# A change to a kernel

A Trainium2 kernel in raw Bass. Each change is traced through the code before it is run; then its result is given, and at the end why.

## The inputs

From the reference program:

~~~python
D_MODEL = 1024
BATCH = 1
SEQ = 256
DEPTH = 2
D_MIX = D_MODEL
HEAD_DIM = 64
A_HEADS = 6
A_DIM = A_HEADS * HEAD_DIM
IDX_HEADS = 4
IDX_DIM = 64
TOPK_MAX = 256
Q_BLOCK = 128
B_HEADS = 6
B_DK = 64
B_DV = 64
B_DIM = B_HEADS * B_DV
HGRN_CHUNK = 64
C_GROUPS = 4
C_DIM = D_MIX - A_DIM - B_DIM
C_GROUP_DIM = C_DIM // C_GROUPS
C_CHUNK = 128
ROPE_THETA = 10000.0
F_DENSE = 2816
N_EXPERTS = 8
TOP_K = 2
F_EXPERT = 3584
N_DENSE = (DEPTH + 1) // 2
N_MOE = DEPTH // 2
EPS = 1e-6
IN_WIDTHS = (A_DIM, HEAD_DIM, HEAD_DIM, IDX_HEADS * IDX_DIM, IDX_DIM, IDX_HEADS, B_HEADS * B_DK, B_HEADS * B_DK, B_HEADS * B_DV, B_HEADS * B_DV, 2 * C_DIM)
IN_DIM = sum(IN_WIDTHS)
N_HEADS = 16
HEAD_DIM_2 = D_MODEL // N_HEADS
HD = N_HEADS * HEAD_DIM_2
ROT_DIM = HEAD_DIM_2 // 4
ROPE_THETA_2 = 500000.0
N_KV_GROUPS = 2
HEADS_PER_GROUP = N_HEADS // N_KV_GROUPS
CMP_LEN = 32
CMP_STRIDE = 16
CMP_HIDDEN = 256
SLC_LEN = 64
SLC_TOPK = 16
WIN = 512
D_FF = 2816
CONV_W = 3
RMS_EPS = 1e-6
def setup_inputs(seed=0):
    out = dict(first_inputs(seed))
    for name, value in second_inputs(seed + 1).items():
        if name != "x":
            out[name + "_2"] = value
    return out
def setup_inputs(seed=0):
    import zlib
    import numpy as np
    out = dict(_drawn_inputs(seed))
    spreads = {}
    factors = {'hgrn_out_norm': 5.776,
     'gmlp_vnorm_g': 6.969,
     'gmlp_vnorm_b': 5.397,
     'gmlp_b_s': 8.0,
     'a_norm_2': 4.771,
     'a_b_f_2': 2.905,
     'a_q_gain_2': 8.0,
     'a_k_gain_2': 7.431,
     'kv_norm_2': 8.0,
     'kc_pe_2': 8.0,
     'vc_pe_2': 62.87,
     'kc_gain_2': 22.422,
     'ks_gain_2': 8.0,
     'kw_gain_2': 8.0,
     'b_norm_2': 8.0,
     'b_b_gate_2': 47.689,
     'b_q_gain_2': 8.0,
     'f_norm_2': 2.732,
     'f_conv_b_2': 5.722}
    for name, (base, spread) in spreads.items():
        noise = np.random.default_rng([zlib.crc32(name.encode()), seed]).standard_normal(out[name].shape)
        drawn = base * np.exp(spread * noise) if base else spread * noise
        out[name] = __import__('jax').numpy.asarray(drawn.astype(out[name].dtype))
    for name, factor in factors.items():
        out[name] = (out[name] * factor).astype(out[name].dtype)
    return out
~~~

## The kernel

This version passes the check below. Parts that the changes do not touch are left out, as marked.

~~~python
from contextlib import ExitStack, contextmanager
import numpy as np
import concourse.bass as bass
from concourse import mybir
F32 = mybir.dt.float32
F32R = mybir.dt.float32r
I32 = mybir.dt.int32
U32 = mybir.dt.uint32
ALU = mybir.AluOpType
ACT = mybir.ActivationFunctionType
AX = mybir.AxisListType
P = 128
D = 1024
KC = D // P
T = 256
TB = T // P
HD = 64
# ... lines 18 to 22 left out
B_HEADS = 6
BD = B_HEADS * HD
# ... lines 25 to 39 left out
LEVELS = 7
AQ, AK, AV, IQ, IK, IW, BQ, BF, BI, BG, CU = 0, 384, 448, 512, 768, 832, 836, 1220, 1604, 1988, 2372
C_ID = 0
# ... lines 43 to 48 left out
C_IOTA = C_INV2 + 8
C_E = C_IOTA + P
C_LM = C_E + (LEVELS + 2) * P
C_END = C_LM + LEVELS * P
AT = [0, P]
def constants():
# ... lines 55 to 69 left out
    for level in range(LEVELS):
# ... lines 71 to 76 left out
        same = p // (2 * m) == f // (2 * m)
        c[:, C_LM + level * P:C_LM + (level + 1) * P] = same & right & (p % (2 * m) < m)
    c[:, C_E + LEVELS * P:C_E + (LEVELS + 1) * P] = p > f
    c[:, C_E + (LEVELS + 1) * P:C_E + (LEVELS + 2) * P] = p <= f
# ... lines 81 to 89 left out
    def got(self, sem, k=1):
        self.waited[sem] = self.waited.get(sem, 0) + k
        return self._value(self.waited[sem], sem)
    def sent(self, sem, k=1):
        self.signalled[sem] = self.signalled.get(sem, 0) + k
        return self._value(self.signalled[sem], sem)
    @contextmanager
    def loop(self, n, rates):
        before = (dict(self.waited), dict(self.signalled))
# ... lines 99 to 107 left out
def build(nc, a, consts, out):
    with ExitStack() as ctx:
        def semaphore(name):
            return ctx.enter_context(nc.semaphore(name))
# ... lines 112 to 154 left out
        heads_tr = semaphore("heads_tr")
        heads_sb = semaphore("heads_sb")
# ... lines 157 to 176 left out
        decay_sum = semaphore("decay_sum")
        decay = semaphore("decay")
# ... lines 179 to 204 left out
        y_free = semaphore("y_free")
        act_ready = semaphore("act_ready")
        cond_tr = semaphore("cond_tr")
        cond_cols = semaphore("cond_cols")
        heads_ready = semaphore("heads_ready")
        idx_scores = semaphore("idx_scores")
# ... lines 211 to 216 stand in the diff
        spatial = semaphore("spatial")
        router_logits = semaphore("router_logits")
        fa_logf_ready = semaphore("fa_logf_ready")
        fa_cumsum = semaphore("fa_cumsum")
        dup_ready = semaphore("dup_ready")
        blk_lo = semaphore("blk_lo")
        cmp_out = semaphore("cmp_out")
        kc_normed = semaphore("kc_normed")
        dve_step = semaphore("dve_step")
# ... lines 226 to 238 left out
        with nc.sbuf_tensor("raw", [P, RAW, SLOT], F32) as raw:
# ... lines 240 to 242 left out
        xT_hi = sb("xT_hi", [P, KC, T], F32R)
        xT_lo = sb("xT_lo", [P, KC, T], F32R)
        aT_hi = sb("aT_hi", [P, NT, T], F32R)
        aT_lo = sb("aT_lo", [P, NT, T], F32R)
        X = sb("X", [P, TB, D])
        Zf = sb("Z", [P, TB * FA_DIM])
        mix = sb("mix", [P, TB, D])
        const = sb("const", [P, C_END])
# ... lines 251 to 253 left out
        ps = ctx.enter_context(nc.psum_tensor("ps", [P, 8, 512], F32))
        ident = const[:, C_ID:C_ID + P]
        ones = const[:, C_M01 + P:C_M01 + 2 * P]
# ... lines 257 to 261 left out
        class Cut:
            def __init__(self, t, at=0):
                self.t, self.at = t, at
            def __call__(self, size_, rows=P, **dims):
                s = self.t[0:rows, self.at:self.at + size_]
                self.at += size_
                assert self.at <= self.t.shape[1], self.at
# ... lines 269 to 283 left out
        posi = small[:, sm.at:sm.at + 3].bitcast(I32)
        sm.at += 3
        top8 = sm(8)
        top_i = small[:, sm.at:sm.at + 8].bitcast(U32)
        sm.at += 8
# ... lines 289 to 295 left out
        overflow = small[:, sm.at:sm.at + 1].bitcast(I32)
        sm.at += 1
# ... lines 298 to 303 left out
        ar = Cut(arena)
        mod = ar(3 * D, m=3)
        a1 = ar.at
        attP = ar(1024)
        attT = ar(1024)
        rope_t = [ar(224) for _ in range(4)]
        headsT = ar(12 * T, n=12)
        idx_rel = ar(1024)
        idx_acc = ar(256)
# ... lines 313 to 320 stand in the diff
        h_t1 = Cut(arena, a1 + 3072)(768, b=2)
        h_t2 = Cut(arena, a1 + 3840)(768, b=2)
        h_kk = Cut(arena, a1 + 4608)(768, b=2)
        h_lb = Cut(arena, a1 + 6144)(768, b=2)
        h_t3 = Cut(arena, a1 + 5376)(768, b=2)
        h_O = Cut(arena, a1)(768, b=2)
        h_sq = Cut(arena, a1 + 768)(768, b=2)
        h_sg = Cut(arena, a1 + 1536)(768, b=2)
        ar.at = a1 + 3072
# ... lines 330 to 333 left out
        ar.at = 0
        kvT = ar(4 * T, n=4, rows=HD)
# ... lines 336 to 338 left out
        b2 = ar.at
# ... lines 340 to 344 left out
        ar.at = b2 + 2048
# ... lines 346 to 349 left out
        ar.at = b2
# ... lines 351 to 354 left out
        ar.at = b2
# ... lines 356 to 358 left out
        peT = ar(16)
        blk32 = ar(480, l=16)
        hidT = ar(60, c=2)
        w2c = ar(256)
        kc_n = ar(128, rows=N_CMP, g=2)
        kc_t = ar(128, rows=N_CMP, g=2)
# ... lines 365 to 370 stand in the diff
        act_f = ar(1024)
        conv_end = b2 + 176 + 512 + 2048
        if conv_end > a1:
            act_g = Cut(arena, conv_end)(1024)
            act_f = Cut(arena, conv_end + 1024)(1024)
        em = Cut(arena, conv_end)
# ... lines 377 to 382 left out
        lb_rows = Cut(arena, a1 + 6912)(768, b=2)
# ... lines 384 to 390 left out
        def rows(w, c0, nk, f0, nf):
            return w[c0 * P:(c0 + nk) * P, f0:f0 + nf].rearrange("(k p) f -> p k f", p=P)
# ... lines 393 to 436 left out
        def _(sp):
# ... lines 438 to 440 left out
            def load(src, nk, nf):
# ... lines 442 to 445 left out
                dst = raw[:, r, 0:nk * nf].rearrange("p (k f) -> p k f", k=nk)
                sp.dma_start(dst, src).then_inc(raw_full[r], 16)
# ... lines 448 to 475 left out
            for name in ORDER:
                if name in SL:
                    for nk, nf, src in SL[name]:
                        load(src, nk, nf)
# ... lines 480 to 503 left out
        def _(pool):
            counts = Counts(pool)
            got, sent = counts.got, counts.sent
            def load(dst, src, sem, **how):
                pool.dma_start(dst, src, **how).then_inc(sem, 16)
# ... lines 509 to 569 left out
        def _(act):
# ... lines 571 to 573 left out
            def split():
# ... lines 575 to 579 left out
                act.activation(w_hi[:, k % HI, 0:LEN[k]], raw[:, r, 0:LEN[k]], ACT.Copy).then_inc(w_hi_ready, 1)
# ... lines 581 to 586 left out
            def experts(to, base):
# ... lines 588 to 592 left out
                def act_high():
                    act.wait_ge(to.act_tr, got(to.act_tr))
                    act.activation(aT_hi[:, :, 0:P], ps[:, 2, :].rearrange("p (j t) -> p j t", j=NT),
                                   ACT.Copy).then_inc(to.act_hi, 1)
                def gathered_high(e):
                    x0 = e % 2 * P
                    act.wait_ge(to.gathered, got(to.gathered))
                    for k in range(2):
                        act.activation(xT_hi[:, 4 * k:4 * k + 4, x0:x0 + P],
                                       ps[:, 6 + k, :].rearrange("p (c t) -> p c t", c=4),
                                       ACT.Copy).then_inc(to.xg_hi_ready, 1)
                def back_columns():
                    act.wait_ge(to.back_tr, got(to.back_tr))
                    act.activation(backT, ps[:, 3, 0:T], ACT.Copy).then_inc(to.back_sb, 1)
                def expert_rows(k):
                    act.wait_ge(w_used, k + 1)
                    act.activation(e_out.rearrange("p (k n) -> p k n", k=2), ps[:, 4:6, :],
                                   ACT.Copy).then_inc(to.out_sb, 1)
# ... lines 611 to 631 left out
            def to_columns():
                for k in range(4):
                    act.wait_ge(tr_psum, got(tr_psum))
                    act.activation(xT_hi[:, 2 * k:2 * k + 2, :],
                                             ps[:, k, :].rearrange("p (k t) -> p k t", k=2), ACT.Copy).then_inc(xT_hi_ready, 1)
            def square_sums(src):
                for b in range(TB):
                    act.activation(H[:, b, :], src[:, b, :], ACT.Square, accum_out=sumsq[:, b:b + 1]).then_inc(sumsq_ready, 1)
# ... lines 640 to 648 left out
            def attend(bufs, T_, sizes):
                def exps(i):
                    nh, W = sizes[i]
                    act.wait_ge(att_centred, got(att_centred))
                    for h in range(nh):
                        s = bufs[i % 2][:, h * 256:h * 256 + W]
                        last = act.activation(s, s, ACT.Exp, bias=negmax[:, i % 2, h:h + 1],
# ... lines 656 to 658 left out
                for i, (nh, W) in enumerate(sizes):
                    if i + 1 < len(sizes):
                        exps(i + 1)
                    kw = min(W, P)
                    n_cols = nh * ((W + P - 1) // P) * P
                    act.wait_ge(att_tr, got(att_tr))
                    for k in range((n_cols + 511) // 512):
                        w = min(512, n_cols - 512 * k)
                        last = act.activation(T_[0:kw, 512 * k:512 * k + w], ps[0:kw, 6 + k, 0:w], ACT.Copy)
                    last.then_inc(att_trcopied, 1)
            def copy_heads(dst, banks, rows_):
                act.wait_ge(heads_tr, got(heads_tr))
                for k, (bank, w) in enumerate(banks):
                    act.activation(dst[0:rows_, 512 * k:512 * k + w], ps[0:rows_, bank, 0:w], ACT.Copy).then_inc(heads_sb, 1)
# ... lines 673 to 676 left out
            def group(base, nt, conv):
                nsl = 2 if nt == NT else 1
                upto(base + 2 * nsl - 1 + HI - 1)
                for j in range(nt):
                    if conv:
                        act.wait_ge(conv_done, got(conv_done))
                        g = cgate[:, j * T:(j + 1) * T]
                    else:
                        act.wait_ge(up_done, got(up_done))
                        g = ps[:, j, 0:T]
                    act.activation(act_g[:, j * T:(j + 1) * T], g, ACT.Silu).then_inc(silu_done, 1)
                    act.wait_ge(act_prod, got(act_prod))
                    act.activation(aT_hi[:, j, :], act_f[:, j * T:(j + 1) * T], ACT.Copy).then_inc(act_hi, 1)
# ... lines 690 to 698 left out
            def cond_columns():
                act.wait_ge(cond_ready, got(cond_ready))
                act.activation(xT_hi[:, 0:4, :].rearrange("p a (b m) -> p (a b) m", b=2),
                                         condT.unsqueeze(2).to_broadcast([P, KC, P]), ACT.Copy).then_inc(cond_hi, 1)
            for l in range(2):
# ... lines 704 to 709 left out
                if l:
                    act.wait_ge(lb_diff, got(lb_diff))
                    act.activation(h_t2[:, :, :], lb_rows, ACT.Exp).then_inc(lb_exp, 1)
# ... lines 713 to 715 left out
                act.activation(h_t1, h_t1, ACT.Exp, scale=-1.0).then_inc(lf_exp, 1)
# ... lines 717 to 719 left out
                if l:
                    act.wait_ge(lf_abs, got(lf_abs))
                    act.activation(h_t1, h_t1, ACT.Exp, scale=-1.0).then_inc(lf_exp, 1)
                    act.wait_ge(lf_exp, sent(lf_exp))
                    act.wait_ge(lf_one, got(lf_one))
                    act.activation(h_t1, h_t1, ACT.Ln).then_inc(lf_ln, 1)
                    act.activation(h_t3[:, 0, :], h_lb[:, 1, :], ACT.Exp).then_inc(lb_comp, 1)
# ... lines 727 to 740 stand in the diff
                act.wait_ge(gelu_uv, sent(gelu_uv))
                root(stat_a[:, 0:12])
                act.wait_ge(ws_tr, got(ws_tr))
                act.activation(wsT.rearrange("p g n -> p (g n)"), ps[:, 0, :], ACT.Copy).then_inc(ws_sb, 1)
                act.activation(bsT, ps[:, 1, 0:4], ACT.Copy).then_inc(ws_sb, 1)
                root(stat_b[:, 0:2])
# ... lines 747 to 753 left out
                else:
                    for b in range(TB):
                        act.wait_ge(gate_diff, got(gate_diff))
                        act.activation(ew[:, 1:2], ew[:, 0:1], ACT.Exp).then_inc(gate_exp, 1)
# ... lines 758 to 779 left out
            act.activation(stat_b, stat_b, ACT.Exp, scale=-1.0).then_inc(lf_exp, 1)
# ... lines 781 to 784 left out
            for hb in range(4):
                act.wait_ge(heads_tr, got(heads_tr))
                for dst, bank in ((qTb, 0), (kTb, 4)):
                    for k in range(2):
                        act.activation(dst[0:66, 512 * k:512 * k + 512], ps[0:66, bank + k, :], ACT.Copy).then_inc(heads_sb, 1)
# ... lines 790 to 792 left out
            def conv_layer(name):
                act.wait_ge(conv_tr, got(conv_tr))
                act.activation(convT, ps[:, 7, 0:176], ACT.Copy).then_inc(conv_sb, 1)
# ... lines 796 to 802 left out
            for n_ in "kv":
                act.wait_ge(raw_tr, got(raw_tr))
                act.activation(rawT, ps[:, 2, :], ACT.Copy).then_inc(raw_sb, 1)
                act.activation(peT, ps[:, 3, 0:16], ACT.Copy).then_inc(raw_sb, 1)
                act.wait_ge(blk_ready, got(blk_ready))
                act.activation(xT_hi[:, 0:2, :].rearrange("p a t -> p (a t)")[:, 0:480],
                                         blk32.rearrange("p l n -> p (l n)"), ACT.Copy).then_inc(blk_hi, 1)
# ... lines 810 to 814 left out
                if n_ == "k":
                    root(stat_a[0:N_CMP, 0:2])
                    act.wait_ge(kc_tr, got(kc_tr))
                    act.activation(kcT[:, :, 0:N_CMP],
                                             ps[0:HD, 7, 0:32].rearrange("p (g n) -> p g n", g=2)[:, :, 0:N_CMP],
                                             ACT.Copy).then_inc(kc_sb, 1)
# ... lines 821 to 826 left out
            for hb in range(4):
                copy_heads(nqT, [(0, 512), (1, 512)], HD)
                attend(nsa_bufs, attT2, [(4, W) for b in range(TB) for W in (N_CMP, (b + 1) * P, (b + 1) * P)])
# ... lines 830 to 833 left out
        def _(pe):
# ... lines 835 to 871 left out
            def to_columns(src):
# ... lines 873 to 880 left out
            def attend(bufs, T_, parts):
                def scores(i):
                    q, k, v, nh, W = parts[i]
# ... lines 884 to 888 left out
                for i, (q, k, v, nh, W) in enumerate(parts):
# ... lines 890 to 898 left out
                    for h in range(nh):
                        for c in range(nch):
                            u = h * nch + c
                            at = h * 256 + c * P
# ... lines 903 to 952 left out
            def experts(to):
                def rows_slot(e, bank, part):
                    x0 = e % 2 * P
                    hi, lo = slot(4)
                    for k in range(4):
                        c = 4 * part + k
                        last = three(ps[:, bank, :], xT_hi[:, c, x0:x0 + P], xT_lo[:, c, x0:x0 + P], hi[:, k, :],
                                     lo[:, k, :], c == 0, c == KC - 1)
                    last.then_inc(w_used, 1)
                def hidden_columns():
                    pe.wait_ge(to.act_rows, got(to.act_rows))
                    for j in range(NT):
                        last = pe.transpose(ps[:, 2, j * P:(j + 1) * P], e_act[:, j * P:(j + 1) * P], ident)
# ... lines 966 to 986 left out
                def back_columns():
                    for b in range(TB):
                        last = pe.transpose(ps[:, 3, b * P:(b + 1) * P], back[:, b, :], ident)
# ... lines 990 to 1031 left out
            pe.transpose(ps[:, 7, 0:KC], cond_rows, ident[0:KC, 0:KC]).then_inc(cond_tr, 1)
            for l in range(2):
# ... lines 1034 to 1040 left out
                for col in [AQ + HD * h for h in range(A_HEADS)] + [AK] + [IQ + HD * h for h in range(IDX_HEADS)] + [IK]:
                    for b in range(TB):
                        last = pe.transpose(ps[0:HD, u // 4, (u % 4) * P:(u % 4 + 1) * P], z[:, b, col:col + HD], ident)
                        u += 1
                last.then_inc(heads_tr, 1)
                pe.wait_ge(heads_sb, got(heads_sb, 6))
                for b in range(TB):
                    W = (b + 1) * P
                    for h in range(IDX_HEADS):
                        last = pe.matmul(ps[:, 2 * b + h // 2, (h % 2) * 256:(h % 2) * 256 + W],
                                         headsT[0:HD, 7 + h, b * P:(b + 1) * P], headsT[0:HD, 11, 0:W],
                                         start=True, stop=True)
                    last.then_inc(idx_scores, 1)
                pe.wait_ge(idx_taken, got(idx_taken))
                attend(att_bufs, attT, [
                    (lambda h, b=b, hb=hb: headsT[0:HD, 3 * hb + h, b * P:(b + 1) * P],
                     lambda h, b=b: headsT[0:HD, 6, 0:(b + 1) * P],
                     lambda h, c: z[:, c, AV:AV + HD], 3, (b + 1) * P)
                    for b in range(TB) for hb in range(2)])
# ... lines 1060 to 1098 stand in the diff
                    A = [h_A[:, (h * TB + b) * P:(h * TB + b + 1) * P] for b in range(TB)]
                    pe.matmul(ps[:, 6, h * HD:(h + 1) * HD], A[0], v[0], start=True, stop=True)
                    pe.matmul(ps[:, 7, h * HD:(h + 1) * HD], h_AX[:, h * P:(h + 1) * P], v[0], start=True, stop=False)
                    last = pe.matmul(ps[:, 7, h * HD:(h + 1) * HD], A[1], v[1], start=False, stop=True)
                last.then_inc(o_out, 1)
                pe.wait_ge(ws_masked, got(ws_masked))
                for g in range(C_GROUPS):
                    pe.transpose(ps[:, 0, g * P:(g + 1) * P], ws[:, g, :], ident)
                pe.transpose(ps[:, 1, 0:4], bs_rows, ident[0:4, 0:4]).then_inc(ws_tr, 1)
                pe.wait_ge(ws_sb, got(ws_sb, 2))
                pe.wait_ge(v_normed, got(v_normed))
                for b in range(TB):
                    for g in range(C_GROUPS):
# ... lines 1112 to 1115 left out
                to_columns(mix)
# ... lines 1117 to 1122 left out
                else:
# ... lines 1124 to 1130 left out
                    tri = const[:, C_E + (LEVELS + 1) * P:C_E + (LEVELS + 2) * P]
# ... lines 1132 to 1150 left out
            tri = const[:, C_E + (LEVELS + 1) * P:C_E + (LEVELS + 2) * P]
# ... lines 1152 to 1155 left out
            for hb in range(4):
                for src, bank in ((qa, 0), (ka, 4)):
                    for h in range(4):
                        for b in range(TB):
                            c = (4 * hb + h) * 66
                            last = pe.transpose(ps[0:66, bank + h // 2, (h % 2) * T + b * P:(h % 2) * T + (b + 1) * P],
                                                src[:, b, c:c + 66], ident)
                last.then_inc(heads_tr, 1)
                pe.wait_ge(heads_sb, got(heads_sb, 4))
                attend(fa_bufs, attT2, [
                    (lambda h, b=b: qTb[0:66, h * T + b * P:h * T + (b + 1) * P],
                     lambda h, b=b: kTb[0:66, h * T:h * T + (b + 1) * P],
                     lambda h, c: z[:, c, 2 * D + (4 * hb + h) * HD:2 * D + (4 * hb + h + 1) * HD], 4, (b + 1) * P)
                    for b in range(TB)])
            to_columns(mix)
            linear("fa_out")
            def conv_layer(l):
                pe.wait_ge(ld_conv, 32 * (l + 1))
                for j in range(4):
                    last = pe.transpose(ps[:, 7, j * 44:(j + 1) * 44], conv_rows[0:44, j, :], ident[0:44, 0:44])
# ... lines 1176 to 1184 left out
            for i, c0 in enumerate((256, 320, 512, 576)):
                for b in range(TB):
                    last = pe.transpose(ps[0:HD, i // 2, (i % 2) * T + b * P:(i % 2) * T + (b + 1) * P],
                                        z[:, b, c0:c0 + HD], ident)
            last.then_inc(heads_tr, 1)
            pe.wait_ge(heads_sb, got(heads_sb, 2))
            for i, name in enumerate("kv"):
                pe.wait_ge(dup_ready, got(dup_ready))
                for g in range(2):
                    for b in range(TB):
                        pe.transpose(ps[:, 2, g * T + b * P:g * T + (b + 1) * P], rawdup[:, b, g * P:(g + 1) * P], ident)
                pe.wait_ge(ld_cmp, 32 * (i + 1))
                pe.transpose(ps[:, 3, 0:16], pe_rows, ident[0:16, 0:16]).then_inc(raw_tr, 1)
# ... lines 1198 to 1219 left out
                if name == "k":
                    pe.wait_ge(kc_normed, got(kc_normed))
                    for g in range(2):
                        last = pe.transpose(ps[0:HD, 7, g * 16:g * 16 + N_CMP], kc_n[:, g, :],
                                            ident[0:N_CMP, 0:N_CMP])
# ... lines 1225 to 1230 left out
            for hb in range(4):
                for h in range(4):
                    for b in range(TB):
                        c = (4 * hb + h) * HD
                        last = pe.transpose(ps[0:HD, h // 2, (h % 2) * T + b * P:(h % 2) * T + (b + 1) * P],
                                            z[:, b, c:c + HD], ident)
                last.then_inc(heads_tr, 1)
                pe.wait_ge(heads_sb, got(heads_sb, 2))
# ... lines 1239 to 1253 left out
        def _(dve):
# ... lines 1255 to 1267 left out
            def step(ins):
                ins.then_inc(dve_step, 1)
                dve.wait_ge(dve_step, sent(dve_step))
            def tt(o, x, y, op):
                step(dve.tensor_tensor(o, x, y, op))
# ... lines 1273 to 1319 left out
            def into_rows(width):
                z = zrows(width)
                def evac(gi, bank, f, nf):
                    step(dve.tensor_copy(z[:, 0, f:f + nf], ps[:, bank, 0:nf]))
                    dve.tensor_copy(z[:, 1, f:f + nf], ps[:, bank + 1, 0:nf]).then_inc(lin_evac, 1)
# ... lines 1325 to 1338 left out
            def ada(name):
# ... lines 1340 to 1348 left out
                def evac(gi, bank, f, nf):
                    dve.tensor_tensor(flat[:, f:f + nf], flat[:, f:f + nf], ps[:, bank, 0:nf], ALU.add).then_inc(lin_evac, 1)
# ... lines 1351 to 1367 left out
            def rope(x, nh, half, cos, sin, tmp, rows_=P):
# ... lines 1369 to 1372 left out
                for o, x_, y in ((t[0], x1, cb), (t[1], x2, sb_), (t[2], x2, cb), (t[3], x1, sb_)):
                    dve.tensor_tensor(o, x_, y, ALU.mult).then_inc(dve_step, 1)
                dve.wait_ge(dve_step, sent(dve_step, 4))
                tt(x1, t[0], t[1], ALU.subtract)
                tt(x2, t[2], t[3], ALU.add)
            def attend(bufs, parts):
                def maxima(i):
                    nh, W, mask, _, _ = parts[i]
                    dve.wait_ge(att_scores, got(att_scores))
                    for h in range(nh):
                        dve.tensor_tensor_reduce(
# ... lines 1384 to 1386 left out
                            accum_out=rowmax[:, i % 2, h:h + 1]).then_inc(dve_step, 1)
                    dve.wait_ge(dve_step, sent(dve_step, nh))
# ... lines 1389 to 1405 left out
            def take_into(dst):
                def take(o, r):
                    nh = r.shape[1]
                    dve.tensor_tensor(dst.rearrange("p (h d) -> p h d", h=nh), o, r.unsqueeze(2).to_broadcast([P, nh, HD]), ALU.mult).then_inc(att_taken, 1)
# ... lines 1410 to 1530 left out
            def head_norm(dst, src, nh, g, rows_=P, sq=None):
                x = src
                t = sq[0:rows_, 0:nh * HD].rearrange("p (h d) -> p h d", h=nh)
                tt(t, x, x, ALU.mult)
                step(dve.tensor_reduce(stat_a[0:rows_, 0:nh], t, AX.X, ALU.add))
                inv_root(stat_a[0:rows_, 0:nh], stat_a[0:rows_, 0:nh], HD)
                tt(dst, x, stat_a[0:rows_, 0:nh].unsqueeze(2).to_broadcast([rows_, nh, HD]), ALU.mult)
                tt(dst, dst, g[0:rows_, :].unsqueeze(1).to_broadcast([rows_, nh, HD]), ALU.mult)
            upto(0)
            step(dve.memset(tick, 0.0))
            dve.wait_ge(ld_const, 16)
            dve.wait_ge(ld_first, 48)
            step(dve.tensor_copy(posf[:, 0:2], posi[:, 0:2]))
            for b in range(TB):
                angles(posf[:, b:b + 1], const[:, C_INV1:C_INV1 + 32], 32, sin1[:, b, :], cos1[:, b, :])
# ... lines 1546 to 1549 left out
            step(dve.tensor_copy(condT, ps[:, 7, 0:KC]))
            dve.wait_ge(ld_x, 16)
            lp_loads = 0
            for l in range(2):
# ... lines 1554 to 1559 left out
                for b in range(TB):
                    for c0, nh in ((AQ, 7), (IQ, 5)):
                        rope(z[:, b, c0:c0 + nh * HD].rearrange("p (h d) -> p h d", h=nh), nh, 32,
# ... lines 1563 to 1565 left out
                for b in range(TB):
                    W = (b + 1) * P
                    dve.wait_ge(idx_scores, got(idx_scores))
                    rel = idx_rel.rearrange("p (h w) -> p h w", h=4)
                    for k in range(2):
                        ts(rel[:, 2 * k:2 * k + 2, 0:W],
                           ps[:, 2 * b + k, :].rearrange("p (h w) -> p h w", h=2)[:, :, 0:W],
# ... lines 1573 to 1576 left out
                    s = idx_acc[:, 0:W]
                    ts(s, rel[:, 0, 0:W], iw_half[:, b, 0:1], ALU.mult)
                    for h in range(1, IDX_HEADS):
                        stt(s, rel[:, h, 0:W], iw_half[:, b, h:h + 1], s, ALU.mult, ALU.add)
                    tt(s, s, const[:, C_M01 + AT[b]:C_M01 + AT[b] + W], ALU.mult)
                    tt(s, s, const[:, C_NEG + AT[b]:C_NEG + AT[b] + W], ALU.add)
                    for _ in range(TOPK // 8):
                        step(dve.max(top8, s))
                        step(dve.match_replace(s, top8, s, GONE))
                    ts(topw[:, 0:W], s, GONE / 2, ALU.is_gt, NEG, ALU.mult)
                    tt(dsa_mask[:, b, 0:W], topw[:, 0:W], const[:, C_NEG + AT[b]:C_NEG + AT[b] + W], ALU.add)
                attend(att_bufs, [(3, (b + 1) * P, dsa_mask[:, b, 0:(b + 1) * P],
                                   take_into(mix[:, b, 192 * hb:192 * hb + 192]), None)
                                  for b in range(TB) for hb in range(2)])
                F = z[:, :, BF:BF + BD]
# ... lines 1592 to 1606 left out
                log_sigmoid(h_LF, F, h_t1)
                if l:
                    lb = h_lb[:, 0:1, :].to_broadcast([P, TB, BD])
                    lcomp = h_lb[:, 1:2, :].to_broadcast([P, TB, BD])
                    tt(h_LF, h_LF, lcomp, ALU.add)
                    tt(h_t2, h_LF, lb, ALU.subtract)
                    tt(h_LF, h_LF, lb, ALU.max)
# ... lines 1614 to 1617 left out
                    dve.wait_ge(lf_one, sent(lf_one))
                    dve.wait_ge(lf_ln, got(lf_ln))
                    tt(h_LF, h_LF, h_t1, ALU.add)
                    dve.wait_ge(lb_comp, got(lb_comp))
                dve.wait_ge(kk_sig, got(kk_sig))
                if l:
                    tt(h_kk, h_kk, h_t3[:, 0:1, :].to_broadcast([P, TB, BD]), ALU.mult)
# ... lines 1625 to 1655 stand in the diff
                beat().then_inc(ws_free, 1)
                dve.wait_ge(ws_free, sent(ws_free))
                tt(h_sq, h_O, h_O, ALU.mult)
                step(dve.tensor_reduce(stat_a[:, 0:12], h_sq.rearrange("p b (h d) -> p (b h) d", d=HD), AX.X, ALU.add))
                inv_root(stat_a[:, 0:12], stat_a[:, 0:12], HD)
                o4 = h_O.rearrange("p b (h d) -> p (b h) d", d=HD)
                tt(o4, o4, stat_a[:, 0:12].unsqueeze(2).to_broadcast([P, 12, HD]), ALU.mult)
                lp_loads += 48
                dve.wait_ge(ld_lp, lp_loads)
                tt(o4, o4, onorm.unsqueeze(1).to_broadcast([P, 12, HD]), ALU.mult)
                dve.wait_ge(gate_silu, got(gate_silu))
                tt(mix[:, :, BD:2 * BD], h_O, h_sg, ALU.mult)
                dve.wait_ge(ld_ws, 32 * (l + 1))
                dve.tensor_tensor(ws, ws, const[:, C_M01:C_M01 + P].unsqueeze(1).to_broadcast([P, 4, P]), ALU.mult).then_inc(ws_masked, 1)
# ... lines 1670 to 1672 left out
                step(dve.tensor_reduce(stat_a[:, 0:2], V, AX.X, ALU.add))
# ... lines 1674 to 1677 left out
                step(dve.tensor_reduce(stat_b[:, 0:2], g_t, AX.X, ALU.add))
# ... lines 1679 to 1681 left out
                dve.tensor_tensor(V, V, vn_b.unsqueeze(1).to_broadcast([P, TB, C_DIM]), ALU.add).then_inc(v_normed, 1)
                dve.wait_ge(v_normed, sent(v_normed))
                dve.wait_ge(spatial, got(spatial))
                for b in range(TB):
                    tt(g_t[:, b, :].rearrange("p (g d) -> p g d", g=4),
                       ps[:, 2 + b, 0:C_DIM].rearrange("p (g d) -> p g d", g=4),
                       bsT.unsqueeze(2).to_broadcast([P, 4, HD]), ALU.add)
                dve.tensor_tensor(mix[:, :, 2 * BD:D], g_t, z[:, :, CU:CU + C_DIM], ALU.mult).then_inc(rows_ready, 1)
# ... lines 1690 to 1704 left out
                else:
                    dve.wait_ge(router_logits, got(router_logits))
                    step(dve.tensor_copy(logits.rearrange("p b e -> p (b e)"), ps[:, 4, 0:16]))
                    iota = const[:, C_IOTA:C_IOTA + 8]
                    for b in range(TB):
                        step(dve.max(top8, logits[:, b, :]))
                        step(dve.max_index(top_i, top8, logits[:, b, :]))
                        step(dve.tensor_copy(top_f, top_i))
# ... lines 1713 to 1716 left out
                        step(dve.reciprocal(ew[:, 2:3], ew[:, 2:3]))
# ... lines 1718 to 1726 left out
                    step(dve.tensor_reduce(most, ps[:, 5, 16:24], AX.X, ALU.max))
                    ts(most, most, float(P), ALU.is_gt)
                    dve.tensor_copy(overflow, most).then_inc(overflow_known, 1)
                    step(dve.memset(acc, 0.0))
                    dve.wait_ge(overflow_known, 1)
                    more_than_128 = dve.value_load(overflow[0:1, 0:1], min_val=0, max_val=1)
                    made = counts.signalled[dve_step]
# ... lines 1734 to 1738 left out
                    added = counts.signalled[dve_step] - made
                    with dve.Else():
                        for sem, total, more in ((w_lo_ready, ROUTED, MOE_SLOTS), (dve_step, made, added)):
# ... lines 1742 to 1764 left out
            step(dve.tensor_copy(posf[:, 0:2], posi[:, 0:2]))
            step(dve.tensor_copy(posf[0:N_CMP, 2:3], posi[0:N_CMP, 2:3]))
            inv2 = const[:, C_INV2:C_INV2 + 8]
# ... lines 1768 to 1778 left out
            tt(fa_logf, z[:, :, 3 * D:FA_DIM], bf_b.unsqueeze(1).to_broadcast([P, TB, HEADS2]), ALU.add)
# ... lines 1780 to 1783 left out
            for src0, dst, g in ((0, qa, qg), (D, ka, kg)):
# ... lines 1785 to 1838 left out
            for i, name in enumerate("kv"):
# ... lines 1840 to 1846 left out
                for s in range(2):
                    part = slice(s * HD, (s + 1) * HD)
                    for g in range(2):
                        src = rawT[part, g * T:(g + 1) * T].rearrange("p (n l s) -> p s l n", l=8, s=2)[:, s, :, :]
# ... lines 1851 to 1882 left out
            dve.tensor_tensor(z[:, :, D:NSA_DIM], z[:, :, D:NSA_DIM], bgate.unsqueeze(1).to_broadcast([P, TB, 3 * HEADS2]), ALU.add).then_inc(bgate_added, 1)
# ... lines 1884 to 1891 left out
            def take_gated(b, hb, kind):
                def take(o, r):
                    g0 = D + kind * HEADS2 + 4 * hb
                    tt(r, r, z[:, b, g0:g0 + 4], ALU.mult)
                    dst = mix[:, b, 256 * hb:256 * hb + 256].rearrange("p (h d) -> p h d", h=4)
                    rb = r.unsqueeze(2).to_broadcast([P, 4, HD])
                    if kind == 0:
                        dve.tensor_tensor(dst, o, rb, ALU.mult).then_inc(att_taken, 1)
# ... lines 1900 to 1947 left out
~~~

## The check

Each version is built for the chip and then run in the instruction-level simulator with its race detector on. The run must end, and the outputs must be finite and agree with the reference within bounds. A version can fail by a data race, a semaphore race, a deadlock, NaN or inf, wrong values, a read of memory that it has not written, or a refusal by the build. The simulator fills memory that was never written with NaN and refuses most reads of bytes that still belong to an earlier tile. The race detector takes semaphore waits and drains, with what follows from them, as order. Queue order serves between TensorE's matmuls and transposes, except in the row-tile case below; on another engine it does not order a compute instruction's write after an earlier compute instruction's read, whatever the distance. It also counts as data races, when nothing orders them, two engines on one PSUM bank and 32-partition quadrant, reads included; two matmuls from different row tiles of one tiling mode into one bank and quadrant; and two Pool instructions in which different Q7 cores both read or both write the same 16 partitions, the cores being counted from each operand's start partition. A wait on an engine's compute instruction covers its earlier compute instructions. Most reads of SBUF or PSUM bytes last written under another tensor's name are refused, padding included.

## Change 1, to the kernel above

~~~diff
--- before.py
+++ after.py
@@ -211,6 +211,8 @@
         rec_rows = semaphore("rec_rows")
         level_prod = semaphore("level_prod")
         weighted = semaphore("weighted")
+        rec_tr = semaphore("rec_tr")
+        rec_cols = semaphore("rec_cols")
         rec_att = semaphore("rec_att")
         ws_masked = semaphore("ws_masked")
         v_normed = semaphore("v_normed")
@@ -313,8 +315,9 @@
         topw = ar(256)
         dsa_mask = ar(512, b=2)
         ar.at = a1
-        h_qT, h_kT = ar(BD // HD * T), ar(BD // HD * T)
-        h_W, h_QW = ar(1536), ar(1536)
+        h_QK = ar(1536)
+        h_W = ar(1536, i=2)
+        ar.at = a1 + 6144
         h_A = ar(1536)
         h_AX = ar(768)
         h_LF = Cut(arena)(768, b=2)
@@ -365,6 +368,11 @@
         kv_sq = ar(512)
         crope = [ar(16, rows=N_CMP) for _ in range(4)]
         krope = [ar(32) for _ in range(4)]
+        def pairs_of(bank):
+            return ps[:, bank:bank + 2, :].rearrange("p k n -> p (k n)")[:, 0:768]
+        def halves(x, level):
+            v = x.rearrange("p (n two m) -> p n two m", two=2, m=1 << level)
+            return v[:, :, 0, :], v[:, :, 1, :]
         att_bufs, fa_bufs, nsa_bufs = (attP, idx_rel), (attP2, fa_sq), (attP2, nq_sq)
         ar.at = a1
         act_g = ar(1024)
@@ -727,14 +735,13 @@
                     act.wait_ge(lb_comp, sent(lb_comp))
                 z = zrows(IN_DIM)
                 act.activation(h_kk, z[:, :, BF:BF + BD], ACT.Sigmoid, scale=-1.0).then_inc(kk_sig, 1)
-                act.wait_ge(heads_tr, got(heads_tr))
-                for k in range(6):
-                    dst = (h_qT if k < 3 else h_kT)[0:HD, 512 * (k % 3):512 * (k % 3) + 512]
-                    act.activation(dst, ps[0:HD, k, :], ACT.Copy).then_inc(heads_sb, 1)
+                act.wait_ge(rec_tr, got(rec_tr))
+                act.activation(h_QK, ps[:, 5:8, :].rearrange("p k n -> p (k n)"), ACT.Copy).then_inc(rec_cols, 1)
                 for level in range(LEVELS + 1):
                     act.wait_ge(decay_sum, got(decay_sum))
-                    act.activation(h_W[0:HD, :].rearrange("p (a n) -> p a n", a=3), ps[0:HD, 0:3, :],
-                                             ACT.Exp).then_inc(decay, 1)
+                    if level >= 2:
+                        act.wait_ge(level_prod, (LEVELS + 2) * l + level)
+                    act.activation(h_W[:, level % 2, :], pairs_of(2 * (level % 2)), ACT.Exp).then_inc(decay, 1)
                 act.wait_ge(o_out, got(o_out))
                 act.activation(h_sg, z[:, :, BG:BG + BD], ACT.Silu).then_inc(gate_silu, 1)
                 act.activation(z[:, :, CU:CU + 2 * C_DIM], z[:, :, CU:CU + 2 * C_DIM], ACT.Gelu).then_inc(gelu_uv, 1)
@@ -1060,39 +1067,52 @@
                 pe.wait_ge(rec_rows, got(rec_rows))
                 u = 0
                 for src, c0 in ((z, BQ), (h_kk, 0)):
+                    for c in range(c0, c0 + BD, P):
+                        for b in range(TB):
+                            last = pe.transpose(ps[:, 5 + u // 4, (u % 4) * P:(u % 4 + 1) * P], src[:, b, c:c + P], ident)
+                            u += 1
+                last.then_inc(rec_tr, 1)
+                def decays(level):
+                    for u in range(6):
+                        b = u % 2
+                        e = C_E + (level + (b if level == LEVELS else 0)) * P
+                        last = pe.matmul(ps[:, 2 * (level % 2) + u // 4, (u % 4) * P:(u % 4 + 1) * P],
+                                         h_LF[:, b, u // 2 * P:(u // 2 + 1) * P], const[:, e:e + P],
+                                         start=True, stop=True)
+                    last.then_inc(decay_sum, 1)
+                def of_head(x, h):
+                    return x[h % 2 * HD:h % 2 * HD + HD]
+                def products(level):
+                    W = h_W[:, level % 2, :]
+                    bank = 4 + 2 * (level % 2)
                     for h in range(B_HEADS):
-                        for b in range(TB):
-                            last = pe.transpose(ps[0:HD, u // 4, (u % 4) * P:(u % 4 + 1) * P],
-                                                src[:, b, c0 + h * HD:c0 + (h + 1) * HD], ident)
-                            u += 1
-                last.then_inc(heads_tr, 1)
-                pe.wait_ge(heads_sb, got(heads_sb, 6))
-                def cut3(t, h, b):
-                    return t[0:HD, (h * TB + b) * P:(h * TB + b + 1) * P]
-                def products(kt, qt):
-                    for h in range(B_HEADS):
+                        w = of_head(W[:, h // 2 * T:(h // 2 + 1) * T], h)
+                        if level == LEVELS:
+                            last = pe.matmul(ps[:, bank + h // 4, h % 4 * P:(h % 4 + 1) * P], w[:, 0:P], w[:, P:T],
+                                             start=True, stop=True)
+                            continue
                         for b in range(TB):
                             u = h * TB + b
-                            last = pe.matmul(ps[:, 3 + u // 4, (u % 4) * P:(u % 4 + 1) * P], cut3(kt, h, b),
-                                             cut3(qt, h, b), start=True, stop=True)
+                            x = w[:, b * P:(b + 1) * P]
+                            last = pe.matmul(ps[:, bank + u // 8, u % 8 * HD:(u % 8 + 1) * HD], x, halves(x, level)[1],
+                                             start=True, stop=True)
                     last.then_inc(level_prod, 1)
-                products(h_kT, h_qT)
+                decays(0)
+                decays(1)
+                pe.wait_ge(rec_cols, got(rec_cols))
+                for h in range(B_HEADS):
+                    for b in range(TB):
+                        u = h * TB + b
+                        c = (h // 2 * TB + b) * P
+                        last = pe.matmul(ps[:, 4 + u // 4, (u % 4) * P:(u % 4 + 1) * P],
+                                         of_head(h_QK[:, 768 + c:768 + c + P], h), of_head(h_QK[:, c:c + P], h),
+                                         start=True, stop=True)
+                last.then_inc(level_prod, 1)
                 for level in range(LEVELS + 1):
-                    for h in range(B_HEADS):
-                        for b in range(TB):
-                            u = h * TB + b
-                            e = C_E + (level + (b if level == LEVELS else 0)) * P
-                            last = pe.matmul(ps[0:HD, u // 4, (u % 4) * P:(u % 4 + 1) * P],
-                                             h_LF[:, b, h * HD:(h + 1) * HD], const[:, e:e + P], start=True, stop=True)
-                    last.then_inc(decay_sum, 1)
-                    pe.wait_ge(weighted, got(weighted))
-                    if level < LEVELS:
-                        products(h_W, h_QW)
-                    else:
-                        for h in range(B_HEADS):
-                            last = pe.matmul(ps[:, 3 + h // 4, (h % 4) * P:(h % 4 + 1) * P], cut3(h_W, h, 0),
-                                             cut3(h_QW, h, 1), start=True, stop=True)
-                        last.then_inc(level_prod, 1)
+                    pe.wait_ge(weighted, got(weighted, 2))
+                    products(level)
+                    if level + 2 <= LEVELS:
+                        decays(level + 2)
                 pe.wait_ge(rec_att, got(rec_att))
                 for h in range(B_HEADS):
                     v = [z[:, b, BI + h * HD:BI + (h + 1) * HD] for b in range(TB)]
@@ -1625,31 +1645,35 @@
                 beat().then_inc(rec_rows, 1)
                 dve.wait_ge(rec_rows, sent(rec_rows))
                 got(heads_sb, 6)
-                dve.wait_ge(heads_sb, got(heads_sb, 6))
-                hs = mix[:, 0, BD:BD + 512]
+                dve.wait_ge(rec_cols, got(rec_cols))
                 dve.wait_ge(level_prod, got(level_prod))
-                for k in range(3):
-                    tt(h_A[:, 512 * k:512 * k + 512].rearrange("p (n t) -> p n t", n=4),
-                       ps[:, 3 + k, :].rearrange("p (n t) -> p n t", n=4),
-                       ident.unsqueeze(1).to_broadcast([P, 4, P]), ALU.mult)
+                tt(h_A.rearrange("p (n t) -> p n t", n=12),
+                   ps[:, 4:7, :].rearrange("p k (n t) -> p (k n) t", n=4),
+                   ident.unsqueeze(1).to_broadcast([P, 12, P]), ALU.mult)
+                def weigh(level):
+                    dve.wait_ge(decay, got(decay))
+                    w = halves(h_W[:, level % 2, :], level)
+                    k, q = halves(h_QK[:, 768:1536], level)[0], halves(h_QK[:, 0:768], level)[1]
+                    dve.tensor_tensor(w[0], k, w[0], ALU.mult).then_inc(weighted, 1)
+                    dve.tensor_tensor(w[1], q, w[1], ALU.mult).then_inc(weighted, 1)
+                def place_level(level):
+                    dve.wait_ge(level_prod, got(level_prod))
+                    found = pairs_of(4 + 2 * (level % 2))
+                    if level == LEVELS:
+                        dve.tensor_copy(h_AX, found).then_inc(rec_att, 1)
+                        dve.wait_ge(rec_att, sent(rec_att))
+                        return
+                    m = 1 << level
+                    n = P // (2 * m)
+                    mask = halves(const[:, C_LM + level * P:C_LM + (level + 1) * P], level)[1].bitcast(I32)
+                    dst = halves(h_A, level)[1].rearrange("p (u n) m -> p u n m", u=12)
+                    step(dve.copy_predicated(dst, mask.unsqueeze(1).to_broadcast([P, 12, n, m]),
+                                             found.rearrange("p (u n m) -> p u n m", u=12, m=m)))
+                weigh(0)
                 for level in range(LEVELS + 1):
-                    dve.wait_ge(decay, got(decay))
-                    w = h_W[0:HD, :]
-                    tt(h_QW[0:HD, :], h_qT[0:HD, :], w, ALU.mult)
-                    dve.tensor_tensor(w, h_kT[0:HD, :], w, ALU.mult).then_inc(weighted, 1)
-                    dve.wait_ge(weighted, sent(weighted))
-                    dve.wait_ge(level_prod, got(level_prod))
                     if level < LEVELS:
-                        m = const[:, C_LM + level * P:C_LM + (level + 1) * P]
-                        for k in range(3):
-                            t = hs.rearrange("p (n t) -> p n t", n=4)
-                            tt(t, ps[:, 3 + k, :].rearrange("p (n t) -> p n t", n=4),
-                               m.unsqueeze(1).to_broadcast([P, 4, P]), ALU.mult)
-                            tt(h_A[:, 512 * k:512 * k + 512], h_A[:, 512 * k:512 * k + 512], hs, ALU.add)
-                    else:
-                        step(dve.tensor_copy(h_AX[:, 0:512], ps[:, 3, :]))
-                        dve.tensor_copy(h_AX[:, 512:768], ps[:, 4, 0:256]).then_inc(rec_att, 1)
-                        dve.wait_ge(rec_att, sent(rec_att))
+                        weigh(level + 1)
+                    place_level(level)
                 dve.wait_ge(o_out, got(o_out))
                 for b in range(TB):
                     step(dve.tensor_copy(h_O[:, b, :], ps[:, 6 + b, 0:BD]))
~~~

### Trace

1. The diff, hunk by hunk.
 - Semaphores `rec_tr` and `rec_cols` are added.
 - Arena: `h_QK` (1536) at a1, `h_W` as two slots of 768 at a1+1536, then `ar.at = a1 + 6144`, so `h_A` and `h_AX` stay in place. `h_qT`, `h_kT` and `h_QW` go.
 - Helpers `pairs_of(bank)` (768 columns of two banks) and `halves(x, level)`.
 - ScalarE: one copy of banks 5-7 into `h_QK`; Exp per level from banks 0-1 or 2-3 into a slot of `h_W`; an absolute wait on `level_prod`.
 - TensorE: paired-head transposes into banks 5-7; `decays` into banks 0-3; `products` into banks 4-5 or 6-7; a first product into banks 4-6.
 - VectorE: one diagonal product, `weigh`, and `place_level` with `copy_predicated`.

2. Does the arena layout collide? `h_QK` covers a1 to a1+1536 and `h_W` covers a1+1536 to a1+3072. `h_t1` starts at a1+3072 and `h_kk` at a1+4608. The old four tensors summed to 6144, so `h_A` begins where it did. `h_O`, `h_sq` and `h_sg` later reuse a1 to a1+2304. ScalarE writes `h_sg` only after `act.wait_ge(o_out, got(o_out))`, and o_out follows rec_att and every product. This closes.

3. Do the removed semaphore counts balance? The old code gave heads_tr one increment and heads_sb six per layer here. TensorE's `got(heads_sb, 6)`, ScalarE's `got(heads_tr)` and VectorE's second `got(heads_sb, 6)` go together. VectorE's remaining bare `got(heads_sb, 6)` accounts for the six attention head copies. rec_tr gets 1 per layer and rec_cols gets 1, waited on by TensorE and VectorE with one `got` each. The counts balance.

4. Transposes: for z, c takes 3 values and b takes 2, so u=0..5; h_kk takes u=6..11. u//4 reaches 2, giving banks 5-7. `h_QK[:, 0:768]` then holds q and `[768:1536]` holds k, with column (pair*2+b)*128 and a head's 64 dimensions on partitions 0-63 (even) or 64-127 (odd). ScalarE's source and destination are both 1536 columns. The first product overwrites banks 5 and 6 only after `pe.wait_ge(rec_cols, got(rec_cols))`, so ScalarE has finished reading them. This closes.

5. Can decay banks or slots be overwritten early?
 - decays(0) uses banks 0-1, decays(1) banks 2-3, and decays(2) banks 0-1 again.
 - decays(2) follows `pe.wait_ge(weighted, got(weighted, 2))` for level 0. VectorE increments weighted after waiting for decay of level 0, which ScalarE raised when its read finished.
 - `h_W[:, 0, :]` is rewritten by Exp at level 2 after `level_prod >= 9*l + 2`, meaning the first product plus products(0).
 - At level 7 the wait is 9*l+7, which is products(5), the previous user of slot 1. There are 1+8=9 increments per layer, matching LEVELS + 2.

6. Does a product bank get overwritten while VectorE reads it? products(0) needs both increments of weigh(0), which VectorE issues after its stepped read of banks 4-6. products(2) needs weigh(2), issued in trip 1 after place_level(0) has stepped. products(7) writes banks 6-7, and o_out writes there after rec_att. The cross-engine order holds.

7. Is there a cycle? weigh(0) needs decay 0, which needs only decays(0). weigh(1) needs decays(1), issued before the loop. place_level(0) needs the second level_prod, from products(0), which needs weigh(0). decays(2) follows without another VectorE wait. In trip 6, weigh(7) needs decays(7), issued after products(5). No cycle appears.

8. Values and indices of `place_level`. At level 0, m=1 and n=64; `found` is [P,12,64,1], the mask [P,12,64,1], and dst steps 128 and 2 with the same counts. At level 6, m=64 and n=1. Each unit has n*m=64 columns, equal to the product's `u % 8 * HD` slices: u=0..7 in the first bank and u=8..11 in the second. The mask is 1.0 where the key is left and the query right, and its integer bits are nonzero. `h_A` starts diagonal, and levels fill disjoint cells. At level 7, `halves` with m=128 separates b=0 and b=1, matching `w[:, 0:P]` and `w[:, P:T]`. The indexing is right.

9. Are operands legal? VectorE reads at most one PSUM tensor in each new instruction, and the SBUF operands start at partition 0. Matmul inputs are `[64,128]` stationary and 64 strided moving columns, with a 64-column fp32 output inside one bank. The builder's treatment of a 2-D output beside a 3-D moving operand is not printed, so no refusal is claimed.

10. What row tiles do the new matmuls use? `of_head(x, h)` returns `x[h % 2 * HD:h % 2 * HD + HD]`. Heads 0, 2 and 4 contract over partitions 0-63, and heads 1, 3 and 5 over partitions 64-127. The Trainium skill, TensorE page, takes the row position from where the operands start in SBUF. The even heads therefore use the row tile at 0 and the odd heads that at 64, in one tiling mode. Before the change, `t[0:HD, ...]` put every head at row 0.

11. Where do these outputs land? In the first product, u = h*TB + b and the bank is `4 + u // 4`. Head 0 has u=0 and 1, in bank 4. Head 1 has u=2 and 3, also in bank 4. Every output is `ps[:, ...]`, which covers all four quadrants. So `pe.matmul` for u=1 (row tile 0) and u=2 (row tile 64) write the same bank and quadrants at columns 128-255 and 256-383. Disjoint columns do not help: the PSUM page of the Trainium skill says different row tiles cannot access one PSUM bank at the same time and leaves the synchronization to software.

12. Does anything order the pair? Between u=1 and u=2 the loop contains no wait; only the final matmul carries `last.then_inc(level_prod, 1)`. Queue order between TensorE instructions does not serve across row tiles of one tiling mode that write one PSUM bank and quadrant. The same happens in bank 5 (heads 2 and 3) and bank 6 (heads 4 and 5).

13. The level products repeat it: at level 0, u=0..7 share bank 4, so heads 0 to 3 alternate row tiles in one bank. At level 7, heads 0 to 3 share bank 6. The decay matmuls contract over all 128 partitions and are unaffected.

14. Weighing: the cross-engine waits, arena and indices close. Steps 10 to 12 leave a conflict present on every schedule, met at the first product of layer 0, before any value reaches an output. The forecast is a data race from matmuls of row tiles 0 and 64 in PSUM bank 4.

Verdict before the run: it fails with a data race (chance of passing: 8 in 100).

### Result

The version failed with a data race.

~~~text
PsumBankConflict: PSUM bank conflict (core 0): PE WRITE(ps) and the earlier PE WRITE(ps) both use PSUM bank 4, partitions 0-31, and nothing orders them: the earlier instruction is PE instruction #555 and engine PE is only synchronized with PE instructions through #541. PSUM collision: two Tensor Engine matmuls from different row tiles (stationary operands at SBUF partitions 0 and 64, tiling mode 64x128) write the same PSUM bank quadrant (partitions 0-127 and 0-127) without ordering. The PE array runs different row tiles of one tiling mode concurrently; on trn2 this is NRT error 1004 (PSUM_COLLISION) at 4 or more fp32 columns per matmul and silently wrong sums at 1-2 columns.
Prior Instruction I-6788 :  PE Matmult out=[dt.float32@ps_set+2176:[[4096, 128], [1, 128]]] in=[dt.float32@arena_set+3200:[[11520, 64], [1, 128]], dt.float32@arena_set+3968:[[11520, 64], [1, 128]]] start_tensor_calc=True stop_tensor_calc=True tile_size=(64, 128) tile_position=(0, 0) 
Current Instruction I-6789 :  PE Matmult out=[dt.float32@ps_set+2304:[[4096, 128], [1, 128]]] in=[dt.float32@arena_set+740352:[[11520, 64], [1, 128]], dt.float32@arena_set+741120:[[11520, 64], [1, 128]]] start_tensor_calc=True stop_tensor_calc=True tile_size=(64, 128) tile_position=(64, 0) 
~~~

## Trying a fix

Steps 10 to 13 found this fault. The earlier write, tile_position=(0, 0), is u=1 of the first product. The current one, (64, 0), is u=2, head 1; both use bank 4. Giving each parity its own banks cures it; `h_A` and `h_AX` take the same order.

~~~diff
--- before.py
+++ after.py
@@ -1081,4 +1081,6 @@
                                          start=True, stop=True)
                     last.then_inc(decay_sum, 1)
+                def by_row_tile(h):
+                    return h % 2 * 3 + h // 2
                 def of_head(x, h):
                     return x[h % 2 * HD:h % 2 * HD + HD]
@@ -1089,11 +1091,11 @@
                         w = of_head(W[:, h // 2 * T:(h // 2 + 1) * T], h)
                         if level == LEVELS:
-                            last = pe.matmul(ps[:, bank + h // 4, h % 4 * P:(h % 4 + 1) * P], w[:, 0:P], w[:, P:T],
+                            last = pe.matmul(ps[:, bank + h % 2, h // 2 * P:(h // 2 + 1) * P], w[:, 0:P], w[:, P:T],
                                              start=True, stop=True)
                             continue
                         for b in range(TB):
-                            u = h * TB + b
+                            u = by_row_tile(h) * TB + b
                             x = w[:, b * P:(b + 1) * P]
-                            last = pe.matmul(ps[:, bank + u // 8, u % 8 * HD:(u % 8 + 1) * HD], x, halves(x, level)[1],
+                            last = pe.matmul(ps[:, bank + u // 6, u % 6 * HD:(u % 6 + 1) * HD], x, halves(x, level)[1],
                                              start=True, stop=True)
                     last.then_inc(level_prod, 1)
@@ -1103,7 +1105,7 @@
                 for h in range(B_HEADS):
                     for b in range(TB):
-                        u = h * TB + b
+                        u = by_row_tile(h) * TB + b
                         c = (h // 2 * TB + b) * P
-                        last = pe.matmul(ps[:, 4 + u // 4, (u % 4) * P:(u % 4 + 1) * P],
+                        last = pe.matmul(ps[:, 4 + u // 3, (u % 3) * P:(u % 3 + 1) * P],
                                          of_head(h_QK[:, 768 + c:768 + c + P], h), of_head(h_QK[:, c:c + P], h),
                                          start=True, stop=True)
@@ -1117,7 +1119,8 @@
                 for h in range(B_HEADS):
                     v = [z[:, b, BI + h * HD:BI + (h + 1) * HD] for b in range(TB)]
-                    A = [h_A[:, (h * TB + b) * P:(h * TB + b + 1) * P] for b in range(TB)]
+                    spot = by_row_tile(h)
+                    A = [h_A[:, (spot * TB + b) * P:(spot * TB + b + 1) * P] for b in range(TB)]
                     pe.matmul(ps[:, 6, h * HD:(h + 1) * HD], A[0], v[0], start=True, stop=True)
-                    pe.matmul(ps[:, 7, h * HD:(h + 1) * HD], h_AX[:, h * P:(h + 1) * P], v[0], start=True, stop=False)
+                    pe.matmul(ps[:, 7, h * HD:(h + 1) * HD], h_AX[:, spot * P:(spot + 1) * P], v[0], start=True, stop=False)
                     last = pe.matmul(ps[:, 7, h * HD:(h + 1) * HD], A[1], v[1], start=False, stop=True)
                 last.then_inc(o_out, 1)
@@ -1648,7 +1651,8 @@
                 dve.wait_ge(rec_cols, got(rec_cols))
                 dve.wait_ge(level_prod, got(level_prod))
-                tt(h_A.rearrange("p (n t) -> p n t", n=12),
-                   ps[:, 4:7, :].rearrange("p k (n t) -> p (k n) t", n=4),
-                   ident.unsqueeze(1).to_broadcast([P, 12, P]), ALU.mult)
+                for k in range(4):
+                    tt(h_A[:, 384 * k:384 * k + 384].rearrange("p (n t) -> p n t", n=3),
+                       ps[:, 4 + k, 0:384].rearrange("p (n t) -> p n t", n=3),
+                       ident.unsqueeze(1).to_broadcast([P, 3, P]), ALU.mult)
                 def weigh(level):
                     dve.wait_ge(decay, got(decay))
@@ -1659,7 +1663,7 @@
                 def place_level(level):
                     dve.wait_ge(level_prod, got(level_prod))
-                    found = pairs_of(4 + 2 * (level % 2))
+                    bank = 4 + 2 * (level % 2)
                     if level == LEVELS:
-                        dve.tensor_copy(h_AX, found).then_inc(rec_att, 1)
+                        dve.tensor_copy(h_AX.rearrange("p (k n) -> p k n", k=2), ps[:, bank:bank + 2, 0:384]).then_inc(rec_att, 1)
                         dve.wait_ge(rec_att, sent(rec_att))
                         return
@@ -1667,7 +1671,8 @@
                     n = P // (2 * m)
                     mask = halves(const[:, C_LM + level * P:C_LM + (level + 1) * P], level)[1].bitcast(I32)
-                    dst = halves(h_A, level)[1].rearrange("p (u n) m -> p u n m", u=12)
-                    step(dve.copy_predicated(dst, mask.unsqueeze(1).to_broadcast([P, 12, n, m]),
-                                             found.rearrange("p (u n m) -> p u n m", u=12, m=m)))
+                    for k in range(2):
+                        dst = halves(h_A[:, 768 * k:768 * k + 768], level)[1].rearrange("p (u n) m -> p u n m", u=6)
+                        step(dve.copy_predicated(dst, mask.unsqueeze(1).to_broadcast([P, 6, n, m]),
+                                                 ps[:, bank + k, 0:384].rearrange("p (u n m) -> p u n m", u=6, m=m)))
                 weigh(0)
                 for level in range(LEVELS + 1):
~~~

Even heads now fill banks 4 and 5 in the first product and odd heads 6 and 7; each level gives each parity one bank of 384 columns. Within a layer, reuse by the other parity follows VectorE's read through `weighted`. Bank 7 is free after `rec_cols`. The readers follow the new order, and the semaphore counts that the trace balanced are unchanged. The remaining risks are an access-pattern refusal of `copy_predicated` and a fault hidden later in the kernel. Chance of passing: 82 in 100.

The patched version passed the check.

The run confirms that nothing else in the check stops the kernel; it was not run on a chip. The patch cures the fault: within each product the two row tiles write different banks, and where a bank passes from one tile to the other between the products of one layer, the wait on `weighted` orders them. No run tested the hunks one by one. Given up are the single diagonal product, now four, and the single predicated copy per level, now two. A wait between an even and an odd pass over the heads would also serve, with more order.

## Why change 1 failed

The deciding rule is that matmuls from different row tiles of one tiling mode may not write one PSUM bank and quadrant unordered. It stands in the check's text, the message and the PSUM page of the Trainium skill. Before the change `t[0:HD, ...]` kept every head's product in row tile 0, where queue order was enough.

The fault is real on trn2: the colliding outputs are 128 columns wide, and the skill page records error 1004 for such pairs at 4 or more fp32 columns.

The trace in hindsight. Steps 10 to 12 decided it and hold.

Step 9 is false in "64 strided moving columns, with a 64-column fp32 output": the first product and the level-7 product move and write 128 columns, and the decay matmuls contract over 128 partitions. Each output still fits one bank.

Step 9's doubt about a 2-D output beside a 3-D moving operand is settled: the patched version keeps `halves(x, level)[1]` with a 2-D output and builds.

Step 13's further collisions follow from the code. No run reached them, and the patched version lacks them. Steps 10 to 13 rest on printed lines; the six attention head copies of step 3 and the definition of `right` behind the mask of step 8 stand in left-out lines.

To carry over. When a change makes matmul operands start in different row tiles of one tiling mode, such as partitions 0 and 64, list the PSUM bank and quadrants of each row tile's outputs and require that two such tiles share no bank and quadrant unless a wait or an explicit drain orders them; disjoint columns do not separate them.
